# A change to a kernel

A Trainium2 kernel in Tile for eight cores. Each change is traced through the code before it is run; then its result is given, and at the end why.

## The inputs

From the reference program:

~~~python
D_MODEL = 1024
BATCH = 1
SEQ = 512
DEPTH = 1
N_MEM = 256
RMS_EPS = 1e-6
GN_EPS = 1e-5
ATT_HEADS = 8
ATT_HEAD_DIM = 64
ATT_WIDTH = ATT_HEADS * ATT_HEAD_DIM
ROT_DIM = ATT_HEAD_DIM // 4
ROPE_THETA = 500000.0
DILATED_PATTERNS = ((128, 1), (512, 4), (2048, 16))
RET_HEADS = 4
RET_HEAD_DIM = 128
RET_WIDTH = RET_HEADS * RET_HEAD_DIM
RET_CHUNK = 128
RET_ROPE_THETA = 10000.0
MIX_WIDTH = ATT_WIDTH + RET_WIDTH
IN_PROJ_WIDTH = 3 * ATT_WIDTH + 4 * RET_WIDTH
XATT_HEADS = 4
XATT_HEAD_DIM = D_MODEL // XATT_HEADS
FFN_HIDDEN = -(-(8 * D_MODEL) // (3 * 256)) * 256
kernel_name = "hymba_dilated_retention_hybrid_layer"
_drawn_inputs = setup_float32
def setup_float32(seed: int = 0) -> dict:
    key = jax.random.key(0)
    ks = jax.random.split(key, 20)
    def w(k, shape, fan_in):
        return jax.random.normal(k, shape, jnp.float32) * (fan_in ** -0.5)
    def gain(k, n):
        return 1.0 + 0.05 * jax.random.normal(k, (DEPTH, n), jnp.float32)
    return {
        "x": jax.random.normal(ks[0], (BATCH, SEQ, D_MODEL), jnp.float32),
        "mem": jax.random.normal(ks[1], (BATCH, N_MEM, D_MODEL), jnp.float32),
        "pre_mix_g": gain(ks[2], D_MODEL),
        "post_mix_g": gain(ks[3], D_MODEL),
        "w_in": w(ks[4], (DEPTH, D_MODEL, IN_PROJ_WIDTH), D_MODEL),
        "attn_gn_g": gain(ks[5], ATT_WIDTH),
        "ret_gn_g": gain(ks[6], RET_WIDTH),
        "w_out": w(ks[7], (DEPTH, MIX_WIDTH, D_MODEL), MIX_WIDTH),
        "pre_mem_g": gain(ks[8], D_MODEL),
        "post_mem_g": gain(ks[9], D_MODEL),
        "mem_norm_g": gain(ks[10], D_MODEL),
        "w_q_mem": w(ks[11], (DEPTH, D_MODEL, D_MODEL), D_MODEL),
        "w_kv_mem": w(ks[12], (DEPTH, D_MODEL, 2 * D_MODEL), D_MODEL),
        "w_o_mem": w(ks[13], (DEPTH, D_MODEL, D_MODEL), D_MODEL),
        "pre_ffn_g": gain(ks[14], D_MODEL),
        "post_ffn_g": gain(ks[15], D_MODEL),
        "w_gate_up": w(ks[16], (DEPTH, D_MODEL, 2 * FFN_HIDDEN), D_MODEL),
        "w_down": w(ks[17], (DEPTH, FFN_HIDDEN, D_MODEL), FFN_HIDDEN),
    }
def setup_float32(seed=0):
    import zlib
    import numpy as np
    out = dict(_drawn_inputs(seed))
    spreads = {}
    factors = {'ret_gn_g': 2.731}
    for name, (base, spread) in spreads.items():
        noise = np.random.default_rng([zlib.crc32(name.encode()), seed]).standard_normal(out[name].shape)
        drawn = base * np.exp(spread * noise) if base else spread * noise
        out[name] = __import__('jax').numpy.asarray(drawn.astype(out[name].dtype))
    for name, factor in factors.items():
        out[name] = (out[name] * factor).astype(out[name].dtype)
    return out
def setup_inputs():
    return {k: jnp.asarray(v).astype(jnp.bfloat16) for k, v in setup_float32(0).items()}
~~~

## The kernel

This version passes the check below. Parts that the changes do not touch are left out, as marked.

~~~python
import math
import ml_dtypes
import numpy as np
import concourse.bass as bass
from concourse import mybir
F32 = mybir.dt.float32
BF = mybir.dt.bfloat16
AF = mybir.ActivationFunctionType
OP = mybir.AluOpType
AX = mybir.AxisListType
GROUPS = [list(range(8))]
def input_shard_spec():
    return {"w_down": (None, ("core_a", "core_b", "hbm"), None)}
def _tables():
    p = np.arange(128)
    pos = (np.arange(4)[None, :] * 128 + p[:, None]).astype(np.float64)
    ident = np.eye(128)
    causal = (p[None, :] >= p[:, None]).astype(np.float64)
    inv = 10000.0 ** (-(np.arange(0, 128, 2) / 128.0))
    ang = pos[:, :, None] * inv
    cosr = np.cos(ang).reshape(128, 256)
    sinr = np.sin(ang).reshape(128, 256)
# ... lines 23 to 25 left out
    acos = np.repeat(np.concatenate([ca, ca], -1)[:, :, None, :], 2, axis=2).reshape(128, 128)
    asin = np.repeat(np.concatenate([-sa, sa], -1)[:, :, None, :], 2, axis=2).reshape(128, 128)
    bfa = np.concatenate([acos, asin], 1).astype(ml_dtypes.bfloat16)
# ... lines 29 to 38 left out
def kernel(tc, ins, outs):
    nc = tc.nc
    out = outs[0]
    V, S, G, T = nc.vector, nc.scalar, nc.gpsimd, nc.tensor
    ident_np, bfa_np, bfb_np, amask_np, gam_np = _tables()
    ident_d = nc.inline_tensor(ident_np, name="c_ident")
    bfa_d = nc.inline_tensor(bfa_np, name="c_bfa")
# ... lines 46 to 48 left out
    dma = nc.sync.dma_start
# ... lines 50 to 56 left out
    ET = mybir.EngineType
    with tc.sbuf_pool(name="sb", bufs=1) as sb, tc.sbuf_pool(name="wk", bufs=2) as wk, tc.psum_pool(name="ps", bufs=1) as ps:
        def B(i, shape, dt=F32):
            return ps.tile(shape, dt, tag=f"b{i}", name=f"b{i}")
        yA = sb.tile([128, 8, 64], BF, name="yA")
        GA = sb.tile([128, 8, 8, 128], BF, name="GA")
        VOA = sb.tile([128, 8, 1024], BF, name="VOA")
        hA = [sb.tile([128, 2, 8, 64], BF, name=f"hA{i}") for i in range(4)]
        RA = sb.tile([128, 8, 64], F32, name="RA")
        pA = [sb.tile([128, 8, 256], BF, name=f"pA{i}") for i in range(2)]
        oA = [sb.tile([128, 8, 256], BF, name=f"oA{i}") for i in range(2)]
        every = [yA, GA, VOA, *hA, RA, *pA, *oA]
        with tc.collective(replica_groups=GROUPS, shared_outs=[e[:] for e in every], sems=len(every)) as cc, tc.manual_schedule(engines={ET.PE, ET.Pool, ET.Activation, ET.DVE}):
            def send(i, src, **kw):
                inc = cc.remote_dma_broadcast_einops(every[i][:], src, remote_sem=cc.sems[i], **kw)
                cc.wait_inc(cc.sems[i], inc, acquire=[every[i][:]])
            grow = sb.tile([128, 128], BF, name="grow")
            grow2 = sb.tile([128, 128], BF, name="grow2")
            V.memset(grow[:], 0.0)
            V.memset(grow2[:], 0.0)
            nhalf = sb.tile([128, 8], F32, name="nhalf")
            V.memset(nhalf[:], -0.5)
            ones1 = sb.tile([1, 64], BF, name="ones1")
            V.memset(ones1[:], 1.0)
            warm = sb.tile([128, 512], BF, name="warm")
            V.memset(warm[:], 0.0)
            ident = sb.tile([128, 128], BF, name="ident")
            S.dma_start(out=ident[:], in_=ident_d[:, :])
            S.dma_start(out=grow[0:8, :], in_=ins["pre_mix_g"][0, :].rearrange("(k p) -> k p", p=128))
            x_sb = sb.tile([128, 4, 1024], BF, tag="a8", name="x_sb")
            dma(out=x_sb[:, 0, :], in_=ins["x"][0, 0:128, :])
            for t in range(1, 4):
                dma(out=x_sb[:, t, :], in_=ins["x"][0, t * 128:(t + 1) * 128, :])
            win = ins["w_in"][0].rearrange("(k p) (j c) -> p k j c", p=128, c=512)
            watt = sb.tile([128, 8, 192], BF, tag="d3", name="watt")
            for j in range(3):
                dma(out=watt[:, :, j * 64:(j + 1) * 64], in_=win[:, :, j, bass.ds(c64, 64)])
            bfa = sb.tile([128, 256], BF, name="bfa")
            dma(out=bfa[:], in_=bfa_d[:, :])
            acos = bfa[:, 0:128].rearrange("p (t j f) -> p t j f", t=4, j=2)
            asin = bfa[:, 128:256].rearrange("p (t j f) -> p t j f", t=4, j=2)
            wret = sb.tile([128, 8, 448], BF, tag="c7", name="wret")
            def load_wret(kc):
                ks = slice(kc * 4, kc * 4 + 4)
                dma(out=wret[:, ks, 0:128], in_=win[:, ks, 3, bass.ds(c128, 128)])
                dma(out=wret[:, ks, 128:256], in_=win[:, ks, 4, bass.ds(c128, 128)])
                dma(out=wret[:, ks, 256:320], in_=win[:, ks, 5, bass.ds(c64, 64)])
                dma(out=wret[:, ks, 320:384], in_=win[:, ks, 5, bass.ds(oth64, 64)])
                dma(out=wret[:, ks, 384:448], in_=win[:, ks, 6, bass.ds(c64, 64)])
            load_wret(0)
            amask = sb.tile([128, 512], F32, name="amask")
            dma(out=amask[:], in_=amask_d[:, :])
            load_wret(1)
            mem = sb.tile([128, 1024], BF, tag="e2", name="mem")
            dma(out=mem[:], in_=ins["mem"][0, bass.ds((pid % 2) * 128, 128), :])
            bfb = sb.tile([128, 640], BF, name="bfb")
            dma(out=bfb[:], in_=bfb_d[:, :])
            causal = bfb[:, 0:128]
            cosr = bfb[:, 128:384].rearrange("p (t f) -> p t f", t=4)
            sinr = bfb[:, 384:640].rearrange("p (t f) -> p t f", t=4)
            gam = sb.tile([128, 8], F32, name="gam")
# ... lines 118 to 122 left out
            wkv = sb.tile([128, 8, 512], BF, tag="a8", name="wkv")
# ... lines 124 to 128 left out
            wq = sb.tile([128, 8, 256], BF, name="wq")
# ... lines 130 to 133 left out
            wo = sb.tile([128, 2, 1024], BF, name="wo")
# ... lines 135 to 137 left out
            xown = sb.tile([128, 512], BF, name="xown")
            for n in range(2):
                dma(out=xown[n * 64:(n + 1) * 64, :], in_=ins["x"][0, bass.ds(c64, 64), n * 512:(n + 1) * 512])
            prow = sb.tile([1, 3, 1024], BF, name="prow")
            for i, nme in enumerate(["post_mix_g", "post_mem_g", "post_ffn_g"]):
                dma(out=prow[:, i, :], in_=ins[nme][0:1, :])
            wout = sb.tile([128, 8, 1024], BF, name="wout")
# ... lines 145 to 147 left out
            def rsq(ssum, n, eps, name, w=1):
                v = sb.tile([128, w], F32, name=name + "v")
                r = sb.tile([128, w], F32, name=name)
                V.tensor_scalar(v[:], ssum, 1.0 / n, eps, OP.mult, OP.add)
                G.tensor_tensor(r[:], v[:], nhalf[:, 0:w], OP.pow)
                return r, v
            def fill(n, bank):
                wps = B(bank, [128, 512])
                for _ in range(n):
                    T.matmul(wps[:], warm[:, 0:128], warm[:], start=True, stop=True)
            def gk(i, w):
                return gcol[:, i * 8:(i + 1) * 8].unsqueeze(2).to_broadcast([128, 8, w])
            fill(6, 5)
            gcol = sb.tile([128, 40], F32, name="gcol")
            ss1 = sb.tile([128, 4], F32, name="ss1")
            rstd1 = sb.tile([128, 4], F32, name="rstd1")
            xT = sb.tile([128, 8, 512], BF, tag="b8", name="xT")
            attP = [B(i, [128, 2, 256]) for i in range(2)]
            retP = [B(2 + i, [128, 512]) for i in range(3)]
            def att_proj(t):
                for k in range(8):
                    T.matmul(attP[t // 2][:, t % 2, 0:192], xT[:, k, t * 128:(t + 1) * 128], watt[:, k, :], start=(k == 0), stop=(k == 7))
            def ret_proj(t, ks):
                for k in ks:
                    T.matmul(retP[t][:, 0:448], xT[:, k, t * 128:(t + 1) * 128], wret[:, k, :], start=(k == 0), stop=(k == 7))
            c0, c1 = range(4), range(4, 8)
            gps = B(3, [128, 8], BF)
            T.transpose(gps[:], grow[0:8, :], ident[0:8, 0:8])
            V.tensor_copy(gcol[:, 0:8], gps[:])
            for t in range(4):
                junk = wk.tile([128, 1024], BF, tag="junk", name="junk")
                S.activation(junk[:], x_sb[:, t, :], AF.Square, accum_out=ss1[:, t:t + 1])
                if t == 0:
                    for hh in range(2):
                        xp = B(6 + hh, [128, 4, 128], BF)
                        for k in range(4):
                            T.transpose(xp[:, k, :], x_sb[:, 0, (hh * 4 + k) * 128:(hh * 4 + k + 1) * 128], ident[:])
                        V.tensor_tensor(xT[:, hh * 4:hh * 4 + 4, 0:128], xp[:], gcol[:, hh * 4:hh * 4 + 4].unsqueeze(2).to_broadcast([128, 4, 128]), OP.mult)
                else:
                    xp = B((6, 4, 6, 7)[t], [128, 8, 128], BF)
                    for k in range(8):
                        T.transpose(xp[:, k, :], x_sb[:, t, k * 128:(k + 1) * 128], ident[:])
                    V.tensor_tensor(xT[:, :, t * 128:(t + 1) * 128], xp[:], gk(0, 128), OP.mult)
                if t in (1, 2):
                    fill(2, 5)
                sv = wk.tile([128, 1], F32, name="sv")
                G.tensor_scalar(sv[:], ss1[:, t:t + 1], 1.0 / 1024, 1e-6, OP.mult, OP.add)
                G.tensor_tensor(rstd1[:, t:t + 1], sv[:], nhalf[:, 0:1], OP.pow)
            retP.append(B(5, [128, 512]))
            aqkv = sb.tile([128, 4, 192], BF, name="aqkv")
            for tp in range(2):
                for t in (tp * 2, tp * 2 + 1):
                    att_proj(t)
                for t in (tp * 2, tp * 2 + 1):
                    S.activation(aqkv[:, t, :], attP[tp][:, t % 2, 0:192], AF.Copy, scale=rstd1[:, t:t + 1])
            ret_proj(0, c0)
            ret_proj(1, c0)
            qk8 = aqkv[:, :, 0:128].rearrange("p t (j f) -> p t j f", j=2)
            ta = wk.tile([128, 4, 2, 16], F32, name="ta")
            tb = wk.tile([128, 4, 2, 16], F32, name="tb")
            V.tensor_tensor(ta[:], qk8[:, :, :, 0:16], acos, OP.mult)
            V.tensor_tensor(tb[:, :, :, 0:8], qk8[:, :, :, 8:16], asin[:, :, :, 0:8], OP.mult)
            V.tensor_tensor(tb[:, :, :, 8:16], qk8[:, :, :, 0:8], asin[:, :, :, 8:16], OP.mult)
            V.tensor_tensor(qk8[:, :, :, 0:16], ta[:], tb[:], OP.add)
            aTp = B(6, [128, 4, 128], BF)
            for t in range(4):
                T.transpose(aTp[:, t, :], aqkv[:, t, 0:128], ident[:])
            ret_proj(2, c0)
            ret_proj(3, range(2))
            aqT = sb.tile([64, 512], BF, name="aqT")
            akT = sb.tile([64, 512], BF, name="akT")
            V.tensor_copy(aqT[:], aTp[0:64].rearrange("p t f -> p (t f)"))
            S.copy(akT[:], aTp[64:128].rearrange("p t f -> p (t f)"))
            y_sb = sb.tile([128, 4, 128], BF, name="y_sb")
            amx = sb.tile([128, 4], F32, name="amx")
            anb = sb.tile([128, 4], F32, name="anb")
            al = sb.tile([128, 4], F32, name="al")
            aO = B(7, [128, 4, 64])
            ape, apT = {}, {}
            def att_s(t):
                n = (t + 1) * 128
                asp = B(t % 2, [128, 512])
                T.matmul(asp[:, 0:n], aqT[:, t * 128:(t + 1) * 128], akT[:, 0:n], start=True, stop=True)
                sm = wk.tile([128, 512], F32, tag="sm", name="sm")
                V.tensor_tensor_reduce(sm[:, 0:n], asp[:, 0:n], amask[:, 512 - n:512], 1.0, -3e38, OP.add, OP.max, amx[:, t:t + 1])
                V.tensor_scalar(anb[:, t:t + 1], amx[:, t:t + 1], -0.125, None, OP.mult)
                ape[t] = wk.tile([128, 512], BF, name=f"pe{t % 2}")
                S.activation(ape[t][:, 0:n], sm[:, 0:n], AF.Exp, bias=anb[:, t:t + 1], scale=0.125, accum_out=al[:, t:t + 1])
            def att_t(t0):
                n = 2 * t0 + 3
                pTp = B(6 if t0 == 0 else 1, [128, 7, 128], BF)
                pT = wk.tile([128, 7, 128], BF, name="pT")
                i = 0
                for t in (t0, t0 + 1):
                    for J in range(t + 1):
                        T.transpose(pTp[:, i, :], ape[t][:, J * 128:(J + 1) * 128], ident[:])
                        apT[t, J] = pT[:, i, :]
                        i += 1
                apT[t0] = (pT, pTp, n)
            def att_tc(t0):
                pT, pTp, n = apT[t0]
                (S.copy if t0 else V.tensor_copy)(pT[:, 0:n], pTp[:, 0:n])
            def att_o(t):
                for J in range(t + 1):
                    T.matmul(aO[:, t, :], apT[t, J], aqkv[:, J, 128:192], start=(J == 0), stop=(J == t))
            rsb = sb.tile([128, 4, 448], BF, name="rsb")
            rrot = sb.tile([128, 4, 2, 128], BF, name="rrot")
            rc = [wk.tile([128, 2, 2, 2, 64], BF, name="rc") for _ in range(2)]
            rs = [wk.tile([128, 2, 2, 2, 64], BF, name="rs") for _ in range(2)]
            def ret_ev(t):
                S.activation(rsb[:, t, :], retP[t][:, 0:448], AF.Copy, scale=rstd1[:, t:t + 1])
            def ret_rope(tp):
                t0 = tp * 2
                q4 = rsb[:, t0:t0 + 2, 0:256].rearrange("p t (a f) -> p t a f", a=4)
                cb = cosr[:, t0:t0 + 2, :].unsqueeze(2).to_broadcast([128, 2, 4, 64])
                sbc = sinr[:, t0:t0 + 2, :].unsqueeze(2).to_broadcast([128, 2, 4, 64])
                V.tensor_tensor(rc[tp][:].rearrange("p t j h f -> p t (j h) f"), q4, cb, OP.mult)
                V.tensor_tensor(rs[tp][:].rearrange("p t j h f -> p t (j h) f"), q4, sbc, OP.mult)
                rc4 = rc[tp][:].rearrange("p t j h f -> p (t j) h f")
                rs4 = rs[tp][:].rearrange("p t j h f -> p (t j) h f")
                ro = rrot[:, t0:t0 + 2].rearrange("p t j (h f) -> p (t j) h f", h=2)
                V.tensor_tensor(ro[:, :, 0, :], rc4[:, :, 0, :], rs4[:, :, 1, :], OP.subtract)
                V.tensor_tensor(ro[:, :, 1, :], rc4[:, :, 1, :], rs4[:, :, 0, :], OP.add)
            ssm = sb.tile([128, 1], F32, name="ssm")
            memn = sb.tile([128, 1024], BF, tag="f2", name="memn")
# ... lines 273 to 280 left out
            pair = sb.tile([128, 256], F32, name="pair")
# ... lines 282 to 286 left out
            junk = wk.tile([128, 1024], BF, tag="junk", name="junk")
            V.tensor_tensor_reduce(junk[:], mem[:], mem[:], 1.0, 0.0, OP.mult, OP.add, ssm[:])
            vm = sb.tile([128, 1], F32, name="vm")
            rstm = sb.tile([128, 1], F32, name="rstm")
# ... lines 291 to 301 left out
            rT = [B(2 + j, [128, 4, 128], BF) for j in range(2)]
            def ret_t(tp):
                for t in (tp * 2, tp * 2 + 1):
                    for j in range(2):
                        T.transpose(rT[j][:, t, :], rrot[:, t, j, :], ident[:])
            wqT = sb.tile([128, 2, 1024], BF, name="wqT")
            def wq_t(d, bank):
                wp = B(bank, [128, 8, 128], BF)
                for k in range(8):
                    T.transpose(wp[:, k, :], wq[:, k, d * 128:(d + 1) * 128], ident[:])
                return wp
            def wq_c(wp, d, hh):
                S.copy(wqT[:, d, hh * 512:(hh + 1) * 512], wp[:, hh * 4:hh * 4 + 4, :].rearrange("p k f -> p (k f)"))
            att_t(2)
            att_tc(2)
            rth = sb.tile([128, 4, 64], F32, name="rth")
            S.activation(rth[:], rsb[:, :, 384:448], AF.Tanh, scale=0.5)
            rgs = sb.tile([128, 4, 64], F32, name="rgs")
# ... lines 320 to 328 left out
            memT = sb.tile([128, 8, 128], BF, name="memT")
# ... lines 330 to 333 left out
            asq = wk.tile([128, 4, 64], F32, name="asq")
# ... lines 335 to 338 left out
            rqT = sb.tile([128, 512], BF, name="rqT")
            rkT = sb.tile([128, 512], BF, name="rkT")
# ... lines 341 to 343 left out
            ass = sb.tile([128, 4], F32, name="ass")
            V.tensor_reduce(ass[:], asq[:], AX.X, OP.add)
            al2 = sb.tile([128, 4], F32, name="al2")
            V.scalar_tensor_tensor(al2[:], al[:], 1e-6, al[:], OP.mult, OP.mult)
            av = sb.tile([128, 4], F32, name="av")
            V.scalar_tensor_tensor(av[:], ass[:], 1.0 / 64, al2[:], OP.mult, OP.add)
            ars = sb.tile([128, 4], F32, name="ars")
            G.tensor_tensor(ars[:], av[:], nhalf[:, 0:4], OP.pow)
            rST = sb.tile([128, 4, 512], BF, name="rST")
# ... lines 353 to 360 left out
            kvT = sb.tile([128, 4, 128], BF, name="kvT")
            def kv_mm(d):
                for k in range(8):
                    T.matmul(kvp[:, d, :], wkv[:, k, d * 128:(d + 1) * 128], memT[:, k, :], start=(k == 0), stop=(k == 7))
            wp0 = wq_t(0, 0)
            wq_c(wp0, 0, 0)
            wq_c(wp0, 0, 1)
            rO = [B(b, [128, 2, 128]) for b in (4, 5)]
            rst = sb.tile([128, 4, 6], F32, name="rst")
            rmv = sb.tile([128, 4, 2], F32, name="rmv")
            rve = sb.tile([128, 4], F32, name="rve")
            rrs = sb.tile([128, 4], F32, name="rrs")
            rn = sb.tile([128, 4, 64], F32, name="rn")
# ... lines 374 to 388 left out
            for t in range(4):
                S.activation(y_sb[:, t, 0:64], aO[:, t, :], AF.Copy, scale=ars[:, t:t + 1])
            S.copy(kvT[:, 0:2], kvp[:, 0:2])
            wq_c(wp1, 1, 0)
            wq_c(wp1, 1, 1)
            V.tensor_tensor(y_sb[:, :, 64:128], rn[:], rrs[:].unsqueeze(2).to_broadcast([128, 4, 64]), OP.mult)
            yTp = B(3, [128, 4, 128], BF)
            for t in range(4):
                T.transpose(yTp[:, t, :], y_sb[:, t, :], ident[:])
            yT = sb.tile([128, 512], BF, name="yT")
            V.tensor_scalar(yT[:], yTp[:].rearrange("p t f -> p (t f)"), gcol[:, 32:33], None, OP.mult)
            send(0, yT[:].rearrange("p (s f) -> p s f", s=8), rearrange="R p S f -> S p R f")
            Gm = sb.tile([128, 8, 128], BF, tag="e2", name="Gm")
            gp = [B((2, 0)[hh], [128, 4, 128]) for hh in range(2)]
            for hh in range(2):
                for k in range(4):
                    kk = hh * 4 + k
                    for d in range(2):
                        T.matmul(gp[hh][:, k, :], wqT[:, d, kk * 128:(kk + 1) * 128], kvT[:, d, :], start=(d == 0), stop=(d == 1))
            for k in range(4):
                S.activation(Gm[:, k, :], gp[0][:, k, :], AF.Copy, scale=gcol[:, 16 + k:17 + k])
            V.tensor_tensor(Gm[:, 4:8, :], gp[1][:], gcol[:, 20:24].unsqueeze(2).to_broadcast([128, 4, 128]), OP.mult)
            send(1, Gm[:], repeat="R p k m -> S p k R m")
            kv_mm(2)
            kv_mm(3)
            V.tensor_copy(kvT[:, 2:4], kvp[:, 2:4])
            VOm = sb.tile([128, 1024], BF, tag="f2", name="VOm")
            for hh in range(2):
                vp = B((1, 4)[hh], [128, 512])
                for d in range(2):
                    T.matmul(vp[:], kvT[:, 2 + d, :], wo[:, d, hh * 512:(hh + 1) * 512], start=(d == 0), stop=(d == 1))
                (V.tensor_copy if hh else S.copy)(VOm[:, hh * 512:(hh + 1) * 512], vp[:])
            send(2, VOm[:], repeat="R p c -> S p R c")
            def square_sum(src, w=256):
                jk = wk.tile([128, w], BF, name=f"jk{w}")
                s1 = wk.tile([128, 1], F32, name="s1")
                S.activation(jk[:], src, AF.Square, accum_out=s1[:])
                return s1
            def pair_sum(parts, bank, pr=0):
                tot = B(bank, [128, 1])
                for i, s1 in enumerate(parts):
                    T.matmul(tot[:], pair[:, pr * 128:(pr + 1) * 128], s1[:], start=(i == 0), stop=(i == len(parts) - 1))
                return tot
            def row_mm(banks, groups, lhs, rhs):
                ya = [B(b, [128, 256]) for b in banks]
                for g in groups:
                    for ch in range(2):
                        for r in g:
                            for n in range(2):
                                T.matmul(ya[ch][n * 64:(n + 1) * 64, :], lhs(r), rhs(r, n * 512 + ch * 256), start=(r == groups[0][0]), stop=(r == groups[-1][-1]))
                return ya
            def post_add(ya, i, res, nm, mid):
                tmp = wk.tile([128, 512], F32, tag="sm", name="ptmp")
                xn = sb.tile([128, 512], BF, name=nm)
                sq = [square_sum(ya[0][:])]
                V.tensor_tensor(tmp[:, 0:256], ya[0][:], gpost[:, i, 0:256], OP.mult)
                sq.append(square_sum(ya[1][:]))
                fill(2, 5)
                tot = pair_sum(sq, 6)
                mid()
                rs_, _ = rsq(tot[:], 1024, 1e-6, nm + "r")
                V.tensor_tensor(tmp[:, 256:512], ya[1][:], gpost[:, i, 256:512], OP.mult)
                for ch in range(2):
                    V.scalar_tensor_tensor(xn[:, ch * 256:(ch + 1) * 256], tmp[:, ch * 256:(ch + 1) * 256], rs_[:], res[:, ch * 256:(ch + 1) * 256], OP.mult, OP.add)
                return xn
            gpost = sb.tile([128, 2, 512], BF, name="gpost")
            gpostq = sb.tile([128, 256], BF, name="gpostq")
            def gain(i, bank):
                gq = B(bank, [128, 512])
                for n in range(2):
                    T.matmul(gq[n * 64:(n + 1) * 64, :], ones1[:], prow[:, i, n * 512:(n + 1) * 512], start=True, stop=True)
                S.copy(gpost[:, i, :], gq[:])
            gain(0, 3)
            ya = row_mm((6, 7), [list(range(8))], lambda r: yA[:, r, :], lambda r, c: wout[:, r, c:c + 256])
            gq4 = B(0, [128, 256])
            def gains():
                gain(1, 3)
                for q in range(4):
                    T.matmul(gq4[q * 32:(q + 1) * 32, :], ones1[:, 0:32], prow[:, 2, q * 256:(q + 1) * 256], start=True, stop=True, tile_position=(0, q * 32))
                fill(3, 5)
            x1 = post_add(ya, 0, xown, "x1", gains)
            wgu = sb.tile([128, 8, 2, 352], BF, name="wgu")
            V.tensor_copy(wgu[0:1, 0, 0, 0:1], x1[0:1, 0:1])
            V.tensor_copy(wgu[0:1, 4, 0, 0:1], x1[0:1, 0:1])
            wgu_v = ins["w_gate_up"][0].rearrange("(k p) (j c) -> p k j c", p=128, c=2816)
            for kc in range(2):
                ks = slice(kc * 4, kc * 4 + 4)
                for j in range(2):
                    dma(out=wgu[:, ks, j, :], in_=wgu_v[:, ks, j, bass.ds(c352, 352)])
            x1T = sb.tile([128, 4, 2, 64], BF, name="x1T")
            sq = []
            for i in range(2):
# ... lines 481 to 483 left out
                V.tensor_copy(x1T[:, i * 2:i * 2 + 2], x1Tp[:])
                sq.append(square_sum(x1[:, i * 256:(i + 1) * 256]))
            S.copy(gpostq[:], gq4[:])
            fill(2, 5)
            scp = [B((2, 3)[h], [128, 256]) for h in range(2)]
            korder = (0, 4, 1, 5, 2, 6, 3, 7)
            for h in range(2):
                for i, k in enumerate(korder):
                    if h == 0 and i == 6:
                        tot = pair_sum(sq, 6)
                    for hp in range(2):
                        T.matmul(scp[h][hp * 64:(hp + 1) * 64], x1T[:, k % 4, k // 4, :], GA[:, k, hp * 4 + h * 2:hp * 4 + h * 2 + 2, :].rearrange("p r m -> p (r m)"), start=(i == 0), stop=(i == 7))
            r2, _ = rsq(tot[:], 1024, 1e-6, "r2")
            r2s = sb.tile([128, 1], F32, name="r2s")
            V.tensor_scalar(r2s[:], r2[:], 1.0 / 16, None, OP.mult)
            fill(5, 5)
            cmx = sb.tile([128, 2], F32, name="cmx")
            cnb = sb.tile([128, 2], F32, name="cnb")
            cl = sb.tile([128, 2], F32, name="cl")
            crl = sb.tile([128, 2], F32, name="crl")
            cp = sb.tile([128, 2, 256], BF, name="cp")
            cT = sb.tile([128, 4, 2, 64], BF, name="cT")
            for h in range(2):
                V.tensor_reduce(cmx[:, h:h + 1], scp[h][:], AX.X, OP.max)
                V.tensor_scalar(cnb[:, h:h + 1], cmx[:, h:h + 1], r2s[:], -1.0, OP.mult, OP.mult)
                S.activation(cp[:, h, :], scp[h][:], AF.Exp, bias=cnb[:, h:h + 1], scale=r2s[:], accum_out=cl[:, h:h + 1])
            for h in range(2):
                V.reciprocal(crl[:, h:h + 1], cl[:, h:h + 1])
                V.tensor_scalar(cp[:, h, :], cp[:, h, :], crl[:, h:h + 1], None, OP.mult)
                cTp = B((1, 4)[h], [128, 2, 2, 64], BF)
                for b in range(2):
# ... lines 515 to 520 left out
            hT = [sb.tile([128, 2, 64], BF, name=f"hT{i}") for i in range(4)]
            sq = []
            for c in range(4):
                hTp = B((4, 1, 2, 3)[c], [128, 2, 64], BF)
                T.transpose(hTp[:].rearrange("p n f -> p (n f)"), x2[:, c * 128:(c + 1) * 128], ident[:])
                V.tensor_tensor(hT[c][:], hTp[:], gcol[:, 24 + c:32:4].unsqueeze(2).to_broadcast([128, 2, 64]), OP.mult)
                send(3 + c, hT[c][:], repeat="R p n f -> S p n R f")
                if c % 2:
                    sq.append(square_sum(x2[:, (c - 1) * 128:(c + 1) * 128]))
            fill(2, 7)
            tot = pair_sum(sq, 6)
            r3, _ = rsq(tot[:], 1024, 1e-6, "r3")
            fill(4, 7)
            Rp = B(1, [128, 64])
            T.matmul(Rp[:], r3[0:64, :].to_broadcast([64, 128]), pair[0:64, 0:64], start=True, stop=True)
            Rm = sb.tile([128, 64], F32, name="Rm")
            V.tensor_copy(Rm[:], Rp[:])
            send(7, Rm[:], repeat="R p f -> S p R f")
            x2q = [sb.tile([128, 256], BF, name=f"x2q{i}") for i in range(2)]
            for hf in range(2):
                for q in range(4):
                    dma(out=x2q[hf][q * 32:(q + 1) * 32, :], in_=x2[(q // 2) * 64 + hf * 32:(q // 2) * 64 + hf * 32 + 32, (q % 2) * 256:(q % 2) * 256 + 256])
            wd = sb.tile([128, 3, 1024], BF, tag="c7", name="wd")
            V.tensor_copy(wd[0:1, 0, 0:1], hT[3][0:1, 0, 0:1])
            V.tensor_copy(wd[0:1, 2, 0:1], hT[3][0:1, 0, 0:1])
            dma(out=wd[:, 0:2, :], in_=ins["w_down"][0, 0:256, :].rearrange("(k p) c -> p k c", p=128))
            dma(out=wd[0:96, 2, :], in_=ins["w_down"][0, 256:352, :])
            fill(2, 7)
            RAh = RA[:].rearrange("p r (h f) -> p h r f", h=2)
            hid = sb.tile([128, 3, 2, 8, 32], BF, tag="d3", name="hid")
            gu = [[B(ht * 2 + j, [128, 8, 2, 32]) for j in range(2)] for ht in range(3)]
            def up_mm(cs, ht):
                w = 128 if ht < 2 else 96
                for j in range(2):
                    for c in cs:
                        for n in range(2):
                            T.matmul(gu[ht][j][0:w].rearrange("p r h f -> p (r h f)"), wgu[:, n * 4 + c, j, ht * 128:ht * 128 + w], hA[c][:, n].rearrange("p r f -> p (r f)"), start=(c == 0 and n == 0), stop=(c == 3 and n == 1))
            for c in range(2):
                for ht in range(3):
                    up_mm((c,), ht)
            tot = B(7, [128, 2])
            eps4 = sb.tile([128, 2], F32, name="eps4")
            for hf in range(2):
                s1 = square_sum(x2q[hf][:], 256)
                T.matmul(tot[:, hf:hf + 1], pair[:, 128:256], s1[:], start=True, stop=True)
            V.tensor_scalar(eps4[:], tot[:], 4e-6 / 1024, 4e-12, OP.mult, OP.add)
            for ht in range(3):
                up_mm((2, 3), ht)
                w = 128 if ht < 2 else 96
                gv, uv = [gu[ht][j][0:w].rearrange("p r h f -> p h r f") for j in range(2)]
                parts = [(0, 2)] if ht < 2 else [(0, 1), (1, 2)]
                gt = wk.tile([128, 2, 8, 32], F32, tag="junk", name="gt")
                th = wk.tile([128, 2, 8, 32], F32, tag="sm", name="th")
                gw = wk.tile([128, 2, 8, 32], F32, name="gw")
                for a, b in parts:
                    V.tensor_tensor(gt[0:w, a:b], gv[:, a:b], RAh[0:w, a:b], OP.mult)
                    S.activation(th[0:w, a:b], gt[0:w, a:b], AF.Tanh, scale=0.5)
                for a, b in parts:
                    V.tensor_tensor(gw[0:w, a:b], gt[0:w, a:b], uv[:, a:b], OP.mult)
                    V.scalar_tensor_tensor(hid[0:w, ht, a:b], th[0:w, a:b], 1.0, gw[0:w, a:b], OP.add, OP.mult)
            part_ = sb.tile([128, 2, 8, 256], BF, tag="b8", name="part")
            part = [part_[:, i] for i in range(2)]
            dps = [[B(b, [128, 2, 256]) for b in bs] for bs in ((6, 7, 0, 1), (2, 3, 4, 5))]
            def down_mm(hf, sp_, s2, hts):
                for ht in hts:
                    w = 128 if ht < 2 else 96
                    for q in range(4):
                        T.matmul(dps[hf][sp_][q * 32:(q + 1) * 32, s2, :], hid[0:w, ht, hf, sp_ * 2 + s2, :], wd[0:w, ht, q * 256:(q + 1) * 256], start=(ht == 0), stop=(ht == 2), tile_position=(0, q * 32))
            for sp_ in range(3):
                down_mm(0, sp_, 0, (0, 1))
            for hf in range(2):
                for sp_ in range(4):
                    down_mm(hf, sp_, 0, (2,) if hf == 0 and sp_ < 3 else (0, 1, 2))
                    down_mm(hf, sp_, 1, (0, 1, 2))
                    (S.copy if sp_ % 2 == 0 else V.tensor_copy)(part[hf][:, sp_ * 2:sp_ * 2 + 2, :], dps[hf][sp_][:])
                send(8 + hf, part[hf], rearrange="R p S f -> S p R f")
            for hf in range(2):
                y4 = B(6 + hf, [128, 256])
# ... lines 599 to 607 left out
                tmp = wk.tile([128, 256], F32, tag="sm", name="tmp4")
                V.tensor_tensor(tmp[:], y4[:], gpostq[:], OP.mult)
                x3 = sb.tile([128, 256], BF, name=f"x3{hf}")
# ... lines 611 to 615 left out
~~~

## The check

Each version is built for the chip and then run in the instruction-level simulator with its race detector on. The run must end, and the outputs must be finite and agree with the reference within bounds. A version can fail by a data race, a semaphore race, a deadlock, NaN or inf, wrong values, a read of memory that it has not written, or a refusal by the build. The simulator fills memory that was never written with NaN and refuses most reads of bytes that still belong to an earlier tile. Tile gives a tile its slot at its first write; tiles of one tag take their slots in the order in which the code first writes them, while other ready work may be reordered; a deadlock over slots is found when the kernel is built.

## Change 1, to the kernel above

~~~diff
--- before.py
+++ after.py
@@ -85,28 +85,29 @@
             S.dma_start(out=grow[0:8, :], in_=ins["pre_mix_g"][0, :].rearrange("(k p) -> k p", p=128))
             x_sb = sb.tile([128, 4, 1024], BF, tag="a8", name="x_sb")
             dma(out=x_sb[:, 0, :], in_=ins["x"][0, 0:128, :])
-            for t in range(1, 4):
-                dma(out=x_sb[:, t, :], in_=ins["x"][0, t * 128:(t + 1) * 128, :])
+            dma(out=x_sb[:, 1, :], in_=ins["x"][0, 128:256, :])
             win = ins["w_in"][0].rearrange("(k p) (j c) -> p k j c", p=128, c=512)
             watt = sb.tile([128, 8, 192], BF, tag="d3", name="watt")
             for j in range(3):
                 dma(out=watt[:, :, j * 64:(j + 1) * 64], in_=win[:, :, j, bass.ds(c64, 64)])
-            bfa = sb.tile([128, 256], BF, name="bfa")
-            dma(out=bfa[:], in_=bfa_d[:, :])
-            acos = bfa[:, 0:128].rearrange("p (t j f) -> p t j f", t=4, j=2)
-            asin = bfa[:, 128:256].rearrange("p (t j f) -> p t j f", t=4, j=2)
+            for t in range(2, 4):
+                dma(out=x_sb[:, t, :], in_=ins["x"][0, t * 128:(t + 1) * 128, :])
             wret = sb.tile([128, 8, 448], BF, tag="c7", name="wret")
-            def load_wret(kc):
-                ks = slice(kc * 4, kc * 4 + 4)
+            def load_wret(ks):
                 dma(out=wret[:, ks, 0:128], in_=win[:, ks, 3, bass.ds(c128, 128)])
                 dma(out=wret[:, ks, 128:256], in_=win[:, ks, 4, bass.ds(c128, 128)])
                 dma(out=wret[:, ks, 256:320], in_=win[:, ks, 5, bass.ds(c64, 64)])
                 dma(out=wret[:, ks, 320:384], in_=win[:, ks, 5, bass.ds(oth64, 64)])
                 dma(out=wret[:, ks, 384:448], in_=win[:, ks, 6, bass.ds(c64, 64)])
-            load_wret(0)
+            load_wret(slice(0, 2))
+            bfa = sb.tile([128, 256], BF, name="bfa")
+            dma(out=bfa[:], in_=bfa_d[:, :])
+            acos = bfa[:, 0:128].rearrange("p (t j f) -> p t j f", t=4, j=2)
+            asin = bfa[:, 128:256].rearrange("p (t j f) -> p t j f", t=4, j=2)
+            load_wret(slice(2, 4))
             amask = sb.tile([128, 512], F32, name="amask")
             dma(out=amask[:], in_=amask_d[:, :])
-            load_wret(1)
+            load_wret(slice(4, 8))
             mem = sb.tile([128, 1024], BF, tag="e2", name="mem")
             dma(out=mem[:], in_=ins["mem"][0, bass.ds((pid % 2) * 128, 128), :])
             bfb = sb.tile([128, 640], BF, name="bfb")
@@ -170,10 +171,11 @@
             def ret_proj(t, ks):
                 for k in ks:
                     T.matmul(retP[t][:, 0:448], xT[:, k, t * 128:(t + 1) * 128], wret[:, k, :], start=(k == 0), stop=(k == 7))
-            c0, c1 = range(4), range(4, 8)
+            c1 = range(4, 8)
             gps = B(3, [128, 8], BF)
             T.transpose(gps[:], grow[0:8, :], ident[0:8, 0:8])
             V.tensor_copy(gcol[:, 0:8], gps[:])
+            aqkv = sb.tile([128, 4, 192], BF, name="aqkv")
             for t in range(4):
                 junk = wk.tile([128, 1024], BF, tag="junk", name="junk")
                 S.activation(junk[:], x_sb[:, t, :], AF.Square, accum_out=ss1[:, t:t + 1])
@@ -188,20 +190,20 @@
                     for k in range(8):
                         T.transpose(xp[:, k, :], x_sb[:, t, k * 128:(k + 1) * 128], ident[:])
                     V.tensor_tensor(xT[:, :, t * 128:(t + 1) * 128], xp[:], gk(0, 128), OP.mult)
-                if t in (1, 2):
-                    fill(2, 5)
+                if t >= 1:
+                    att_proj(t - 1)
+                if t == 3:
+                    att_proj(3)
                 sv = wk.tile([128, 1], F32, name="sv")
                 G.tensor_scalar(sv[:], ss1[:, t:t + 1], 1.0 / 1024, 1e-6, OP.mult, OP.add)
                 G.tensor_tensor(rstd1[:, t:t + 1], sv[:], nhalf[:, 0:1], OP.pow)
             retP.append(B(5, [128, 512]))
-            aqkv = sb.tile([128, 4, 192], BF, name="aqkv")
             for tp in range(2):
                 for t in (tp * 2, tp * 2 + 1):
-                    att_proj(t)
-                for t in (tp * 2, tp * 2 + 1):
                     S.activation(aqkv[:, t, :], attP[tp][:, t % 2, 0:192], AF.Copy, scale=rstd1[:, t:t + 1])
-            ret_proj(0, c0)
-            ret_proj(1, c0)
+            for t in range(4):
+                ret_proj(t, range(2))
+            ret_proj(0, range(2, 4))
             qk8 = aqkv[:, :, 0:128].rearrange("p t (j f) -> p t j f", j=2)
             ta = wk.tile([128, 4, 2, 16], F32, name="ta")
             tb = wk.tile([128, 4, 2, 16], F32, name="tb")
@@ -212,8 +214,8 @@
             aTp = B(6, [128, 4, 128], BF)
             for t in range(4):
                 T.transpose(aTp[:, t, :], aqkv[:, t, 0:128], ident[:])
-            ret_proj(2, c0)
-            ret_proj(3, range(2))
+            ret_proj(1, range(2, 4))
+            ret_proj(2, range(2, 4))
             aqT = sb.tile([64, 512], BF, name="aqT")
             akT = sb.tile([64, 512], BF, name="akT")
             V.tensor_copy(aqT[:], aTp[0:64].rearrange("p t f -> p (t f)"))
@@ -363,7 +365,7 @@
                 for k in range(8):
                     T.matmul(kvp[:, d, :], wkv[:, k, d * 128:(d + 1) * 128], memT[:, k, :], start=(k == 0), stop=(k == 7))
             wp0 = wq_t(0, 0)
-            wq_c(wp0, 0, 0)
+            V.tensor_copy(wqT[:, 0, 0:512], wp0[:, 0:4, :].rearrange("p k f -> p (k f)"))
             wq_c(wp0, 0, 1)
             rO = [B(b, [128, 2, 128]) for b in (4, 5)]
             rst = sb.tile([128, 4, 6], F32, name="rst")
@@ -392,19 +394,21 @@
             wq_c(wp1, 1, 0)
             wq_c(wp1, 1, 1)
             V.tensor_tensor(y_sb[:, :, 64:128], rn[:], rrs[:].unsqueeze(2).to_broadcast([128, 4, 64]), OP.mult)
-            yTp = B(3, [128, 4, 128], BF)
-            for t in range(4):
-                T.transpose(yTp[:, t, :], y_sb[:, t, :], ident[:])
-            yT = sb.tile([128, 512], BF, name="yT")
-            V.tensor_scalar(yT[:], yTp[:].rearrange("p t f -> p (t f)"), gcol[:, 32:33], None, OP.mult)
-            send(0, yT[:].rearrange("p (s f) -> p s f", s=8), rearrange="R p S f -> S p R f")
             Gm = sb.tile([128, 8, 128], BF, tag="e2", name="Gm")
             gp = [B((2, 0)[hh], [128, 4, 128]) for hh in range(2)]
-            for hh in range(2):
+            def g_mm(hh):
                 for k in range(4):
                     kk = hh * 4 + k
                     for d in range(2):
                         T.matmul(gp[hh][:, k, :], wqT[:, d, kk * 128:(kk + 1) * 128], kvT[:, d, :], start=(d == 0), stop=(d == 1))
+            g_mm(0)
+            yTp = B(3, [128, 4, 128], BF)
+            for t in range(4):
+                T.transpose(yTp[:, t, :], y_sb[:, t, :], ident[:])
+            g_mm(1)
+            yT = sb.tile([128, 512], BF, name="yT")
+            V.tensor_scalar(yT[:], yTp[:].rearrange("p t f -> p (t f)"), gcol[:, 32:33], None, OP.mult)
+            send(0, yT[:].rearrange("p (s f) -> p s f", s=8), rearrange="R p S f -> S p R f")
             for k in range(4):
                 S.activation(Gm[:, k, :], gp[0][:, k, :], AF.Copy, scale=gcol[:, 16 + k:17 + k])
             V.tensor_tensor(Gm[:, 4:8, :], gp[1][:], gcol[:, 20:24].unsqueeze(2).to_broadcast([128, 4, 128]), OP.mult)
@@ -412,22 +416,17 @@
             kv_mm(2)
             kv_mm(3)
             V.tensor_copy(kvT[:, 2:4], kvp[:, 2:4])
-            VOm = sb.tile([128, 1024], BF, tag="f2", name="VOm")
-            for hh in range(2):
-                vp = B((1, 4)[hh], [128, 512])
-                for d in range(2):
-                    T.matmul(vp[:], kvT[:, 2 + d, :], wo[:, d, hh * 512:(hh + 1) * 512], start=(d == 0), stop=(d == 1))
-                (V.tensor_copy if hh else S.copy)(VOm[:, hh * 512:(hh + 1) * 512], vp[:])
-            send(2, VOm[:], repeat="R p c -> S p R c")
             def square_sum(src, w=256):
                 jk = wk.tile([128, w], BF, name=f"jk{w}")
                 s1 = wk.tile([128, 1], F32, name="s1")
                 S.activation(jk[:], src, AF.Square, accum_out=s1[:])
                 return s1
-            def pair_sum(parts, bank, pr=0):
-                tot = B(bank, [128, 1])
+            def pair_sum(parts, bank, pr=0, total=None, tot=None):
+                first = tot is None
+                if first:
+                    tot = B(bank, [128, 1])
                 for i, s1 in enumerate(parts):
-                    T.matmul(tot[:], pair[:, pr * 128:(pr + 1) * 128], s1[:], start=(i == 0), stop=(i == len(parts) - 1))
+                    T.matmul(tot[:], pair[:, pr * 128:(pr + 1) * 128], s1[:], start=(first and i == 0), stop=((total is None or not first) and i == len(parts) - 1))
                 return tot
             def row_mm(banks, groups, lhs, rhs):
                 ya = [B(b, [128, 256]) for b in banks]
@@ -443,8 +442,10 @@
                 sq = [square_sum(ya[0][:])]
                 V.tensor_tensor(tmp[:, 0:256], ya[0][:], gpost[:, i, 0:256], OP.mult)
                 sq.append(square_sum(ya[1][:]))
-                fill(2, 5)
-                tot = pair_sum(sq, 6)
+                fill(1, 5)
+                tot = pair_sum(sq[:1], 2, total=2)
+                fill(1, 5)
+                pair_sum(sq[1:], 2, total=2, tot=tot)
                 mid()
                 rs_, _ = rsq(tot[:], 1024, 1e-6, nm + "r")
                 V.tensor_tensor(tmp[:, 256:512], ya[1][:], gpost[:, i, 256:512], OP.mult)
@@ -462,10 +463,16 @@
             ya = row_mm((6, 7), [list(range(8))], lambda r: yA[:, r, :], lambda r, c: wout[:, r, c:c + 256])
             gq4 = B(0, [128, 256])
             def gains():
+                VOm = sb.tile([128, 1024], BF, tag="f2", name="VOm")
+                for hh in range(2):
+                    vp = B((1, 4)[hh], [128, 512])
+                    for d in range(2):
+                        T.matmul(vp[:], kvT[:, 2 + d, :], wo[:, d, hh * 512:(hh + 1) * 512], start=(d == 0), stop=(d == 1))
+                    (V.tensor_copy if hh else S.copy)(VOm[:, hh * 512:(hh + 1) * 512], vp[:])
+                send(2, VOm[:], repeat="R p c -> S p R c")
                 gain(1, 3)
                 for q in range(4):
                     T.matmul(gq4[q * 32:(q + 1) * 32, :], ones1[:, 0:32], prow[:, 2, q * 256:(q + 1) * 256], start=True, stop=True, tile_position=(0, q * 32))
-                fill(3, 5)
             x1 = post_add(ya, 0, xown, "x1", gains)
             wgu = sb.tile([128, 8, 2, 352], BF, name="wgu")
             V.tensor_copy(wgu[0:1, 0, 0, 0:1], x1[0:1, 0:1])
@@ -489,22 +496,24 @@
             korder = (0, 4, 1, 5, 2, 6, 3, 7)
             for h in range(2):
                 for i, k in enumerate(korder):
-                    if h == 0 and i == 6:
+                    if h == 0 and i == 3:
                         tot = pair_sum(sq, 6)
                     for hp in range(2):
                         T.matmul(scp[h][hp * 64:(hp + 1) * 64], x1T[:, k % 4, k // 4, :], GA[:, k, hp * 4 + h * 2:hp * 4 + h * 2 + 2, :].rearrange("p r m -> p (r m)"), start=(i == 0), stop=(i == 7))
-            r2, _ = rsq(tot[:], 1024, 1e-6, "r2")
-            r2s = sb.tile([128, 1], F32, name="r2s")
-            V.tensor_scalar(r2s[:], r2[:], 1.0 / 16, None, OP.mult)
-            fill(5, 5)
             cmx = sb.tile([128, 2], F32, name="cmx")
             cnb = sb.tile([128, 2], F32, name="cnb")
             cl = sb.tile([128, 2], F32, name="cl")
             crl = sb.tile([128, 2], F32, name="crl")
             cp = sb.tile([128, 2, 256], BF, name="cp")
             cT = sb.tile([128, 4, 2, 64], BF, name="cT")
+            V.tensor_reduce(cmx[:, 0:1], scp[0][:], AX.X, OP.max)
+            r2, _ = rsq(tot[:], 1024, 1e-6, "r2")
+            r2s = sb.tile([128, 1], F32, name="r2s")
+            V.tensor_scalar(r2s[:], r2[:], 1.0 / 16, None, OP.mult)
+            fill(5, 5)
             for h in range(2):
-                V.tensor_reduce(cmx[:, h:h + 1], scp[h][:], AX.X, OP.max)
+                if h:
+                    V.tensor_reduce(cmx[:, h:h + 1], scp[h][:], AX.X, OP.max)
                 V.tensor_scalar(cnb[:, h:h + 1], cmx[:, h:h + 1], r2s[:], -1.0, OP.mult, OP.mult)
                 S.activation(cp[:, h, :], scp[h][:], AF.Exp, bias=cnb[:, h:h + 1], scale=r2s[:], accum_out=cl[:, h:h + 1])
             for h in range(2):
@@ -531,11 +540,6 @@
             tot = pair_sum(sq, 6)
             r3, _ = rsq(tot[:], 1024, 1e-6, "r3")
             fill(4, 7)
-            Rp = B(1, [128, 64])
-            T.matmul(Rp[:], r3[0:64, :].to_broadcast([64, 128]), pair[0:64, 0:64], start=True, stop=True)
-            Rm = sb.tile([128, 64], F32, name="Rm")
-            V.tensor_copy(Rm[:], Rp[:])
-            send(7, Rm[:], repeat="R p f -> S p R f")
             x2q = [sb.tile([128, 256], BF, name=f"x2q{i}") for i in range(2)]
             for hf in range(2):
                 for q in range(4):
@@ -545,7 +549,6 @@
             V.tensor_copy(wd[0:1, 2, 0:1], hT[3][0:1, 0, 0:1])
             dma(out=wd[:, 0:2, :], in_=ins["w_down"][0, 0:256, :].rearrange("(k p) c -> p k c", p=128))
             dma(out=wd[0:96, 2, :], in_=ins["w_down"][0, 256:352, :])
-            fill(2, 7)
             RAh = RA[:].rearrange("p r (h f) -> p h r f", h=2)
             hid = sb.tile([128, 3, 2, 8, 32], BF, tag="d3", name="hid")
             gu = [[B(ht * 2 + j, [128, 8, 2, 32]) for j in range(2)] for ht in range(3)]
@@ -555,15 +558,15 @@
                     for c in cs:
                         for n in range(2):
                             T.matmul(gu[ht][j][0:w].rearrange("p r h f -> p (r h f)"), wgu[:, n * 4 + c, j, ht * 128:ht * 128 + w], hA[c][:, n].rearrange("p r f -> p (r f)"), start=(c == 0 and n == 0), stop=(c == 3 and n == 1))
-            for c in range(2):
-                for ht in range(3):
-                    up_mm((c,), ht)
-            tot = B(7, [128, 2])
-            eps4 = sb.tile([128, 2], F32, name="eps4")
-            for hf in range(2):
-                s1 = square_sum(x2q[hf][:], 256)
-                T.matmul(tot[:, hf:hf + 1], pair[:, 128:256], s1[:], start=True, stop=True)
-            V.tensor_scalar(eps4[:], tot[:], 4e-6 / 1024, 4e-12, OP.mult, OP.add)
+            for ht in range(3):
+                up_mm((0,), ht)
+            Rp = B(1, [128, 64])
+            T.matmul(Rp[:], r3[0:64, :].to_broadcast([64, 128]), pair[0:64, 0:64], start=True, stop=True)
+            Rm = sb.tile([128, 64], F32, name="Rm")
+            V.tensor_copy(Rm[:], Rp[:])
+            send(7, Rm[:], repeat="R p f -> S p R f")
+            for ht in range(3):
+                up_mm((1,), ht)
             for ht in range(3):
                 up_mm((2, 3), ht)
                 w = 128 if ht < 2 else 96
@@ -580,7 +583,7 @@
                     V.scalar_tensor_tensor(hid[0:w, ht, a:b], th[0:w, a:b], 1.0, gw[0:w, a:b], OP.add, OP.mult)
             part_ = sb.tile([128, 2, 8, 256], BF, tag="b8", name="part")
             part = [part_[:, i] for i in range(2)]
-            dps = [[B(b, [128, 2, 256]) for b in bs] for bs in ((6, 7, 0, 1), (2, 3, 4, 5))]
+            dps = [[B(b, [128, 2, 256]) for b in (6, 7, 0, 1)], None]
             def down_mm(hf, sp_, s2, hts):
                 for ht in hts:
                     w = 128 if ht < 2 else 96
@@ -588,6 +591,13 @@
                         T.matmul(dps[hf][sp_][q * 32:(q + 1) * 32, s2, :], hid[0:w, ht, hf, sp_ * 2 + s2, :], wd[0:w, ht, q * 256:(q + 1) * 256], start=(ht == 0), stop=(ht == 2), tile_position=(0, q * 32))
             for sp_ in range(3):
                 down_mm(0, sp_, 0, (0, 1))
+            tot = B(2, [128, 2])
+            eps4 = sb.tile([128, 2], F32, name="eps4")
+            for hf in range(2):
+                s1 = square_sum(x2q[hf][:], 256)
+                T.matmul(tot[:, hf:hf + 1], pair[:, 128:256], s1[:], start=True, stop=True)
+            V.tensor_scalar(eps4[:], tot[:], 4e-6 / 1024, 4e-12, OP.mult, OP.add)
+            dps[1] = [B(b, [128, 2, 256]) for b in (3, 2, 4, 5)]
             for hf in range(2):
                 for sp_ in range(4):
                     down_mm(hf, sp_, 0, (2,) if hf == 0 and sp_ < 3 else (0, 1, 2))
~~~

### Trace

1. The diff in order.
 a. Input loads: `x_sb` tiles 2 and 3 move behind `watt`; `load_wret` takes a slice and is called with 0:2, 2:4, 4:8; the `bfa` load moves between those calls. Tags a8, d3, c7.
 b. `c0` is dropped and the `aqkv` tile() call moves up; `att_proj` moves into the transpose loop and replaces `fill(2, 5)`. Banks 0, 1, 5.
 c. `ret_proj` is cut into k ranges 0:2 and 2:4. Banks 2 to 5.
 d. One `wqT` copy moves from ScalarE to VectorE.
 e. `g_mm(0)`, the `yTp` transposes and `g_mm(1)` are interleaved. Banks 2, 3, 0.
 f. The `VOm` block and `send(2, ...)` move into `gains()`; `pair_sum` gains `total` and `tot`; `post_add` puts `tot` in bank 2 instead of 6.
 g. Cross attention: `pair_sum` at i == 3; the first `tensor_reduce` moves before `rsq`.
 h. `Rp`, `Rm`, `send(7, ...)` move behind `up_mm((0,), ht)`. Bank 1 against the `gu` banks 0 to 5.
 i. `eps4` and its `tot` move to bank 2 after the first `down_mm` calls; `dps[1]` is built later as banks 3, 2, 4, 5.

2. Loads. Do the three slices cover `wret`? 0:2, 2:4 and 4:8 make k = 0 to 7, each with columns 0 to 448. `x_sb` receives row tile 0, then 1, then 2 and 3. `acos` and `asin` are named before `V.tensor_tensor(ta[:], ...)`. Every byte has a writer before its reader.

3. Attention projection. For t = 1 the loop runs `att_proj(0)`, for t = 2 `att_proj(1)`, for t = 3 `att_proj(2)` and `att_proj(3)`. Each reads `xT` columns whose `V.tensor_tensor(xT...)` stands earlier. Could `start=(k == 0)` of `att_proj(1)` spoil `att_proj(0)` in bank 0? The start clears bits, not data, over the whole bank (the Trainium skill, PSUM page), but group 0 has finished with k = 7, so its sums stay. The scaled copies read `rstd1` after the GpSimd writes. Closed.

4. Retention projection. t = 0 to 3 take k = 0, 1; then t = 0, 1, 2 take k = 2, 3. For t = 3 the old code also issued only `range(2)` in the printed part, so each t ends at the same progress as before. Bank 3 was `gps`, read by `V.tensor_copy(gcol[:, 0:8], gps[:])`; bank 4 was the t = 1 `xp`, and bank 5 was `fill(6, 5)`, which has no reader. All those accesses precede the new tiles. Four groups are open at once, but in four different banks. Whether an omitted line still names `c0` cannot be seen.

5. `V.tensor_copy(wqT[:, 0, 0:512], ...)`: a PSUM read by VectorE into bf16 SBUF is legal, and 4 by 128 elements fill 512. Closed.

6. `g_mm(0)` reads `kvT[:, 0:2]` after `S.copy(kvT[:, 0:2], kvp[:, 0:2])`, and `wqT` after both copies of each half. It is hoisted ahead of the transposes of `y_sb`, on which it does not depend. `gp[0]` in bank 2, `yTp` in bank 3 and `gp[1]` in bank 0 are three separate slots, so none waits for another. The sends of 0 and 1 keep their order.

7. `post_add`. The first call is `pair_sum(sq[:1], 2, total=2)`: first is True, start True, stop False. The second is given `tot`: start False, stop True. Between them `fill(1, 5)` writes bank 5 only, so the bits of bank 2 stand and the second matmul adds. Does bank 2 hold anything live for x1? Its last printed owner is `gp[0]`, read by the four `S.activation(Gm...)` calls, earlier in order. `rsq(tot[:])` reads it before `scp[0]` takes bank 2. The second `post_add` is called in omitted lines; its `ya` banks are not shown, and no finding rests on them.

8. `gains()` now writes `VOm` through `vp` in banks 1 and 4. `kvT[:, 2:4]` is copied from `kvp` before, and `wo` is loaded. `tot` in bank 2 stays open across this while PE does other banks; its reader `rsq` needs nothing from `gains` but order. `gq4` in bank 0 follows `gp[1]`, which is read by `V.tensor_tensor(Gm[:, 4:8, :]...)`. `send(2)` still precedes the use of `VOA`. Nothing here blocks.

9. Cross attention. `pair_sum(sq, 6)` at i = 3 puts `tot` in bank 6, outside `scp` banks 2 and 3. `cmx[:, 0:1]` is written once before the loop and `if h:` writes column 1. Both columns have a writer before `cnb`.

10. `Rp`. The tiles are `gu = [[B(ht * 2 + j, ...) for j in range(2)] for ht in range(3)]`: ht 0 has banks 0 and 1, ht 1 has 2 and 3, ht 2 has 4 and 5. The new order is:
 `for ht in range(3): up_mm((0,), ht)`
 `Rp = B(1, [128, 64])`
 `T.matmul(Rp[:], r3[0:64, :]...)`
 `for ht in range(3): up_mm((1,), ht)`.
 The question is whether bank 1 is free at the `Rp` matmul.
 First trip, ht = 0: j = 0 writes `gu[0][0]` in bank 0, and j = 1 writes `gu[0][1]`, whose first write takes the only slot of tag b1 (`ps` has bufs=1). Trips ht = 1 and 2 take banks 2 to 5. After c = 0 the `gu[0][1]` group is open, since stop needs c == 3 and n == 1.

11. When is `gu[0][1]` released? Its remaining accessors are `up_mm((1,), 0)`, `up_mm((2, 3), 0)` and the read `V.tensor_tensor(gw[0:w, a:b], gt[0:w, a:b], uv[:, a:b], OP.mult)` for ht = 0. All stand after the `Rp` matmul in the code. `Rp` cannot take slot b1 until those end. PE is in `tc.manual_schedule(engines={ET.PE, ...})`, so its program order is kept, and `up_mm((1,), 0)` sits behind the `Rp` matmul on it. `Rp` waits for matmuls queued behind itself.

12. Would a free PE order help? The reader of `uv` takes `gt`, which is written from `RAh`; `RA` is filled by `send(7, Rm[:], ...)`; `Rm` is copied from `Rp`. So the release of `gu[0][1]` needs `RA`, and `RA` needs `Rp`, which needs that release. The cycle also holds through data alone. Could `Rp` take b1 before `gu[0][1]`? Tiles of one tag are first written in code order, and the code writes `gu[0][1]` first. In the kernel before the change the `Rp` matmul and its copy stood ahead of every `up_mm`, so the slot was free again in time. The cycle is closed.

13. Remaining part. `tot = B(2, [128, 2])` comes after `gu[1][0]` is fully read, and `V.tensor_scalar(eps4...)` reads it before `dps[1][1]`, also bank 2, is first written. `dps[0]` banks 6, 7, 0, 1 follow the last reads of `gu[0]`. The two columns of `tot` each use start with stop at once, so nothing accumulates across them. Sound by itself, though reached only behind step 11.

14. Weighing. The reorderings of steps 2 to 9 hold on the printed lines, and step 13 does too. The fault of steps 10 to 12 lies on every schedule: tag b1 has one slot, `gu[0][1]` holds it with an open group, and `Rp` is asked for in the middle. No memory is overwritten, because Tile makes `Rp` wait for the slot; so the cycle over slots is found at build time, ahead of any run-time symptom. The forecast is a deadlock.

Verdict before the run: it deadlocks (chance of passing: 3 in 100).

### Result

The version deadlocked.

~~~text
concourse.bass_interp.DeadlockException: Deadlock detected!
Tile b1_986 (needed by I-987, InstMatmult from kernel.py::564) is waiting for a slot of tag 'b1' (without tag= or offset=, a tile's tag is its name) of pool 'ps' (bufs=1); all of that tag's slots are held by b1_969.
If the tiles on a line above must be live at the same time, raise bufs= for their tag or give some of them another tag.
Core 0, ins I-989, InstTensorCopy from kernel.py::566 deadlocked waiting for instruction I-987, InstMatmult from kernel.py::564 to complete in instruction I-989
Core 0, ins I-990, InstRemoteDMABroadcastHostgenTriggerAnt from kernel.py::71 deadlocked waiting for instruction I-989, InstTensorCopy from kernel.py::566 to complete in instruction I-990
Core 0, ins I-991, InstRemoteWaitInc from kernel.py::72 deadlocked waiting for instruction I-990, InstRemoteDMABroadcastHostgenTriggerAnt from kernel.py::71 to complete in instruction I-991
Core 0, ins I-992, InstMatmult from kernel.py::560 deadlocked waiting for instruction I-987, InstMatmult from kernel.py::564 to start in instruction I-992
Core 0, ins I-993, InstMatmult from kernel.py::560 deadlocked waiting for instruction I-992, InstMatmult from kernel.py::560 to start in instruction I-993
Core 0, ins I-994, InstMatmult from kernel.py::560 deadlocked waiting for instruction I-993, InstMatmult from kernel.py::560 to start in instruction I-994
Core 0, ins I-998, InstMatmult from kernel.py::560 deadlocked waiting for instruc
~~~

## Trying a fix

Steps 10 to 12 found this. b1_986 is `Rp`, b1_969 is `gu[0][1]`, and I-987 is the `Rp` matmul, with I-992 queued behind it. The repair must give `Rp` a bank outside 0 to 5; bank 7 holds only unread `fill(4, 7)` output.

~~~diff
--- before.py
+++ after.py
@@ -561,5 +561,5 @@
             for ht in range(3):
                 up_mm((0,), ht)
-            Rp = B(1, [128, 64])
+            Rp = B(7, [128, 64])
             T.matmul(Rp[:], r3[0:64, :].to_broadcast([64, 128]), pair[0:64, 0:64], start=True, stop=True)
             Rm = sb.tile([128, 64], F32, name="Rm")
~~~

Tag b7 is then first written by `fill(4, 7)`, `Rp` and `dps[0][1]`, in that order. The fill precedes `Rp` on PE, and `V.tensor_copy(Rm[:], Rp[:])` frees the slot before `down_mm` asks for it, so the open `gu` groups block nothing. The risk is what the deadlock hid: the later `tot` in bank 2, the reordered `dps[1]`, the left-out tail, or a race. On the printed lines these hold, so a pass is likely. Chance of passing: 88 in 100.

The patched version passed the check.

The pass confirms that bank 7 breaks the cycle over b1 and that the deadlock hid no second fault from the check; the patched version was not run on a chip. The patch cures the fault for the check and keeps the whole change apart from the bank of `Rp`. "The repair must give `Rp` a bank outside 0 to 5" is too strong: putting the matmul and copy back ahead of every `up_mm` also frees b1 in time.

## Why change 1 failed

A tag with bufs=1 has one slot, which its tile keeps until its last access; the message reports that `b1_969` holds the one slot of tag 'b1'. A tile of that tag placed between two accesses of the holder cannot start if those left depend on it, through data or through the order of one engine. Before the change, the `Rm` copy had read `Rp` ahead of the first write of `gu[0][1]`.

On a chip. The build stops while the instructions are being ordered, so no program exists and nothing reaches a chip.

The trace in hindsight. The forecast was right, by the real cause, and steps 10 to 12 decided it.

Step 8 is false in "`tot` in bank 2 stays open across this": the second `pair_sum`, with `tot` given, has stop True, and `mid()` runs after it, so the group is closed; only the tile stays live until `rsq` reads it.

Step 8 also rests on left-out lines for the load of `wo` and for the use of `VOA`. Step 7 leaves the second `post_add` open, and step 4 a possible leftover `c0`. The pass of the patched version, with one line altered, settles these doubts for the check, together with the `dps` and `eps4` reordering of step 13.

To carry over. When a PSUM tile's matmul is moved in between the partial passes of accumulating tiles, list which bank tags those tiles hold until their last access. If the moved matmul's own tile needs one of those slots, check whether any access left to the holder depends on the moved matmul, through data or through the order of its engine.
